# A change to a kernel

A Trainium2 kernel in raw Bass. Each change is traced through the code before it is run; then its result is given, and at the end why.

## The inputs

From the reference program:

~~~python
D_MODEL = 1024
BATCH = 1
SEQ = 256
DEPTH = 2
GRID_W = 64
ROPE_THETA = 10000.0
EPS = 1e-6
Q_BLOCK = 128
MLA_HEADS = 8
MLA_Q_LORA = 256
MLA_KV_LORA = 128
MLA_NOPE = 64
MLA_ROPE = 32
MLA_V = 64
MLA_QK = MLA_NOPE + MLA_ROPE
GQA_HEADS = 8
GQA_KV_HEADS = 2
GQA_HEAD_DIM = 64
POOL_WINDOWS = (2, 4, 8, 16)
POOL_GROUPS = 4
POOL_GROUP = 128
POOL_WIDTH = POOL_GROUPS * POOL_GROUP
N_BRANCH = 3
MLA_OUT = MLA_HEADS * MLA_V
GQA_OUT = GQA_HEADS * GQA_HEAD_DIM
D_FF = 2816
CONV_W = 3
IN_SIZES = (MLA_Q_LORA, MLA_KV_LORA, MLA_ROPE,
            GQA_HEADS * GQA_HEAD_DIM, GQA_KV_HEADS * GQA_HEAD_DIM, GQA_KV_HEADS * GQA_HEAD_DIM,
            POOL_WIDTH, N_BRANCH * D_MODEL)
IN_WIDTH = (MLA_Q_LORA + MLA_KV_LORA + MLA_ROPE
            + (GQA_HEADS + 2 * GQA_KV_HEADS) * GQA_HEAD_DIM
            + POOL_WIDTH + N_BRANCH * D_MODEL)
N_MIXERS = 4
HEAD_DIM = 64
N_HEADS = D_MODEL // HEAD_DIM
ROT_DIM = HEAD_DIM // 4
ROPE_THETA_2 = 500000.0
N_HEADS_DIL = 8
def setup_inputs(seed=0):
    out = dict(first_inputs(seed))
    for name, value in second_inputs(seed + 1).items():
        if name != "x":
            out[name + "_2"] = value
    return out
def setup_inputs(seed=0):
    import zlib
    import numpy as np
    out = dict(_drawn_inputs(seed))
    spreads = {}
    factors = {'mla_q_norm_g': 5.753,
     'mla_kv_norm_g': 3.21,
     'mla_q_head_g': 5.183,
     'mla_k_head_g': 4.9,
     'gqa_q_head_g': 5.758,
     'gqa_k_head_g': 5.49,
     'ffn_conv_b': 4.636,
     'g_ple_2': 30.18}
    for name, (base, spread) in spreads.items():
        noise = np.random.default_rng([zlib.crc32(name.encode()), seed]).standard_normal(out[name].shape)
        drawn = base * np.exp(spread * noise) if base else spread * noise
        out[name] = __import__('jax').numpy.asarray(drawn.astype(out[name].dtype))
    for name, factor in factors.items():
        out[name] = (out[name] * factor).astype(out[name].dtype)
    return out
~~~

## The kernel

This version passes the check below. Parts that the changes do not touch are left out, as marked.

~~~python
from contextlib import ExitStack
import numpy as np
import concourse.bass as bass
from concourse import mybir
F32 = mybir.dt.float32
F32R = mybir.dt.float32r
I32 = mybir.dt.int32
ALU = mybir.AluOpType
ACT = mybir.ActivationFunctionType
AXIS_X = mybir.AxisListType.X
P = 128
SEQ = 256
TT = SEQ // P
D = 1024
# ... lines 15 to 18 left out
MLA_QK = NOPE + ROPE
GQA_H, GQA_KV, HD = 8, 2, 64
# ... lines 21 to 29 left out
DIL_N = 2 * P + 2 * P
PLE = 256
GRID_W = 64
PANEL = 512
UNIT = 1024
# ... lines 35 to 44 left out
def panels_of(first, last, width=PANEL):
# ... lines 46 to 88 left out
SKEWED = 4
BY_HALVES = ("dil_out", "out")
def weight_units():
    units, loads, at = [], [], 0
    for name, layer, source, rows, panels in weight_plan():
        kts = rows // P
        own = []
        for n, panel in enumerate(panels):
# ... lines 97 to 100 left out
            for k0 in first + list(range(len(first), kts, step)):
                nk = 1 if k0 in first else min(step, kts - k0)
# ... lines 103 to 154 left out
def constants():
# ... lines 156 to 175 left out
    order, parts = dilated_order(), []
# ... lines 177 to 187 left out
KTS = {p[0]: p[3] // P for p in weight_plan()}
# ... lines 189 to 191 left out
STAGE_MIX, STAGE_FFN = (0, 2), (1, 3)
STAGE_SB, STAGE_DIL = 4, 7
STAGE_FF, STAGE_PLE = (5, 8), (6, 9)
# ... lines 195 to 228 left out
class Plan:
# ... lines 230 to 232 left out
        self.units, self.loads, self.total = weight_units()
# ... lines 234 to 250 left out
    def add(self, *step):
        self.steps.append(step)
    def after(self, units, what):
        self.due.append([units, what])
    def prefetch(self, n, last=None):
# ... lines 256 to 296 left out
        units = self.own_units(name, l)[:SKEWED]
# ... lines 298 to 336 left out
    def post_normed(self, g, name, l, units, into, take, extra, fill=None):
# ... lines 338 to 357 left out
        add = self.add
# ... lines 359 to 402 left out
    def first_pass(self, name, l):
        units = self.own_units(name, l)[-SKEWED:]
# ... lines 405 to 409 left out
    def mixing(self, l):
        g = STAGE_MIX[l]
        add = self.add
# ... lines 413 to 500 left out
        self.whole("out", l, None, SKEWED)
        units = self.first_pass("out", l)
# ... lines 503 to 509 left out
        turns, last = self.turns(g, 0), units[-1] + SKEWED
        self.cap = last - 2
# ... lines 512 to 515 left out
        self.cap = last - 1
# ... lines 517 to 522 left out
        self.cap = last
        self.late_low.add(last)
# ... lines 525 to 534 left out
        add("split_low", last)
        self.cap = last + 1
# ... lines 537 to 552 left out
    def stick_breaking(self):
        add, g, n_pairs = self.add, STAGE_SB, SB_H // 2
# ... lines 555 to 558 left out
        product = self.linear("sb_out", 0, None, SKEWED)
# ... lines 560 to 586 left out
    def second_ffn(self, l):
        add = self.add
# ... lines 589 to 594 left out
        self.whole("ff_out", l, self.y_panel(STAGE_PLE[l]), SKEWED + 1)
# ... lines 596 to 602 left out
            add("take_gate", l, panel)
            if l + 1 == DEPTH:
                add("store", panel)
            elif panel:
                self.half_done(STAGE_DIL, 1)
            else:
                self.after(2, lambda: self.half_done(STAGE_DIL, 0))
        self.post_normed(STAGE_PLE[l], "ff_out", l, self.first_pass("ff_out", l), "ple_gate", take_gate, (("keep", l),),
                         lambda: embed(1))
        if l + 1 < DEPTH:
            self.whole("ple_gate", l, take_gate)
            return
# ... lines 615 to 626 stand in the diff
        self.after(5, lambda: add("dil_scales"))
        def turn_late():
            if late:
                add("dil_turn", *late.pop())
        def take(panel):
            add("take_dt", panel // 2, panel % 2)
            turn_late()
            late.append((panel // 2, panel % 2))
        self.whole("dil_qk", 0, take)
        values = self.linear("dil_values", 0, lambda hp: add("take_dv", hp))
        product = self.own_units("dil_out", 0)
        next(values)
# ... lines 639 to 686 left out
        self.eng, self.own, self.n, self.met = eng, own, 0, {}
    def wait_ge(self, sem, value):
        if self.met.get(sem.name, 0) < value:
            self.met[sem.name] = value
            self.eng.wait_ge(sem, value)
# ... lines 692 to 707 left out
class Kernel:
# ... lines 709 to 711 left out
        self.units, self.loads = self.plan.units, self.plan.loads
        self.sems = {}
        self.memory()
    def sem(self, name):
        if name not in self.sems:
            self.sems[name] = self.ctx.enter_context(self.nc.semaphore(name))
        return self.sems[name]
    def at(self, *step):
        return self.plan.place[step]
    def panel_done(self, q, name, l, panel):
        q.wait_ge(self.sem("w_used"), self.plan.panel_end[name, l, panel])
# ... lines 723 to 727 left out
    def acc(self, name, panel, l=0):
# ... lines 729 to 731 left out
    def memory(self):
        sb = self.sb
        small = (("consts", N_HELD), ("stat", 320), ("minus_half", 32), ("cols", DEPTH * (N_FIRST_COLS + N_SECOND_COLS)),
                 ("rstd_row", SEQ), ("angles", 64), ("dil_tables", 4 * TT * DIL_ROT // 2))
        self.consts, self.stat, self.half, self.cols, self.r_row, self.angles, self.dil_tables = (
# ... lines 737 to 740 left out
        self.x = by_token(sb("residual", TT * D))
        self.junk = [sb(f"squares{i}", PANEL) for i in range(TT)]
        self.diag = self.junk[0][:, 0:TT * P]
        self.rows = sb("rows", D)
        self.raw = [sb(f"w_raw{i}", UNIT) for i in range(RAW_SLOTS)]
        self.wh = [sb(f"w_high{i}", UNIT, F32R) for i in range(SPLIT_SLOTS)]
        self.wl = [sb(f"w_low{i}", UNIT, F32R) for i in range(SPLIT_SLOTS)]
        first = by_part(sb("x_parts", 2 * DK * SEQ, F32R))
        self.scr = sb("scratch", 4 * UNIT)
        psum = self.ctx.enter_context(self.nc.psum_tensor("psum", [P, 8 * PANEL], F32))[:, :]
        self.bank = [psum[:, i * PANEL:(i + 1) * PANEL] for i in range(8)]
        self.slot = [psum[:, 2 * i * PANEL:2 * (i + 1) * PANEL] for i in range(4)]
        self.xn = self.y = by_token(self.scr[:, 0:TT * D])
        self.arriving = by_tile(self.scr[:, 0:DK * SEQ])
        self.mix, self.ffn, self.up_sums = [], [], []
        for l in range(DEPTH):
            self.mix.append(self.mixing_memory(l))
            with ExitStack() as ctx:
                self.ffn.append([by_tile(sb(f"ffn_{i}_{l}", FT * SEQ, F32R, ctx)) for i in ("high", "low")])
# ... lines 760 to 766 left out
        for l in range(DEPTH):
            with ExitStack() as ctx:
                a = [by_tile(sb(f"ff_{i}_{l}", D_FF_2 // P * SEQ, F32R, ctx)) for i in ("high", "low")]
                emb = by_tile(sb(f"ple_turned_{l}", PLE // P * SEQ, F32, ctx))
                e = [by_tile(sb(f"ple_{i}_{l}", 2 * SEQ, F32R, ctx)) for i in ("high", "low")]
                self.ff.append((a, emb, e, by_token(sb(f"ple_up_{l}", TT * D, F32, ctx))))
    def mixing_memory(self, l):
        m = {}
        with ExitStack() as ctx:
            sb = lambda name, floats, dt=F32: self.sb(f"{name}_{l}", floats, dt, ctx)
            m["gates"] = sb("gates", 3 * TT * D)
# ... lines 778 to 788 left out
            m["mixed"] = [by_tile(sb(f"mixed_{i}", DK * SEQ, F32R)) for i in ("high", "low")]
# ... lines 790 to 804 left out
    def stick_memory(self):
        with ExitStack() as ctx:
            sb = lambda name, floats, dt=F32: self.sb(name, floats, dt, ctx)
            self.sb_q, self.sb_k = by_tile(sb("sb_q", DK * SEQ)), by_tile(sb("sb_k", DK * SEQ))
            self.sb_v = by_token(sb("sb_v", TT * D))
            self.sb_out = [by_tile(sb(f"sb_out_{i}", DK * SEQ, F32R)) for i in ("high", "low")]
# ... lines 811 to 813 left out
            self.sb_fails = [[part(sb(f"sb_fail_{what}{i}", 2 * NZ, F32R)) for what in ("high", "low")] for i in range(2)]
# ... lines 815 to 817 left out
    def dilated_memory(self):
        with ExitStack() as ctx:
# ... lines 820 to 825 left out
            self.dil_out = [by_tile(sb(f"dil_out_{i}", 4 * SEQ, F32R)) for i in ("high", "low")]
# ... lines 827 to 838 left out
        at = DEPTH * N_FIRST_COLS + l * N_SECOND_COLS
# ... lines 840 to 849 left out
    def unit_view(self, held, u):
        return held[u["n"] % SPLIT_SLOTS][:, 0:u["w"] * u["nk"]]
# ... lines 852 to 860 left out
    def sync(self, eng):
        q = Queue(eng, None)
        dram, sem = self.dram, self.sem
# ... lines 864 to 869 left out
        for step in self.plan.steps:
# ... lines 871 to 903 left out
            elif kind == "load_positions":
                q.wait_ge(sem("w_used"), self.plan.panel_end["ffn_down", 1, 1])
# ... lines 906 to 911 left out
            elif kind == "load_ff":
                l, = key
                q.wait_ge(sem("y_added"), self.at("y_add", STAGE_FF[l], 1, 1))
                q.wait_ge(sem("w_used"), self.plan.panel_end["dil_out" if l else "sb_out", 0, 1])
# ... lines 916 to 918 left out
                              ).then_inc(sem("small_loaded"), 16)
            elif kind == "load_dil":
                q.wait_ge(sem("w_used"), self.plan.panel_end["ple_gate", 0, 1])
                q.wait_ge(sem("x_gated"), self.at("take_gate", 0, 1))
                eng.dma_start(self.rows, dram["second_rows"][1, 0].partition_broadcast(P)
                              ).then_inc(sem("gains_loaded"), 16)
                at = CONSTS["dil_add"][0]
                n = TT * (DIL_N + SEQ)
                eng.dma_start(self.dil_mask, dram["consts"][:, at:at + n]).then_inc(sem("masks_loaded"), 16)
            elif kind == "store":
                panel, = key
                q.wait_ge(sem("x_gated"), self.at("take_gate", DEPTH - 1, panel))
# ... lines 931 to 940 stand in the diff
        return to_order(out), got if len(got.shape) > 2 else in_order(got)
    def units_of(self, load):
        return max(u["n"] for u in self.units if u["load"] == load) + 1
    def operands(self, u):
        name, l = u["name"], u["layer"]
        if name in ("proj", "gates_early", "gates"):
            return self.features[STAGE_MIX[l]]
        if name == "up_q":
            return self.mix[l]["gqa_out"]
        if name == "up_kv":
            return [a[:, 2:3, :] for a in self.mix[l]["gqa_out"]]
        if name == "branch_gqa":
# ... lines 953 to 980 left out
    def operand_ready(self, q, u, k, t):
        name, l, sem, at = u["name"], u["layer"], self.sem, self.at
        if name in ("proj", "gates_early", "gates") and l == 0:
            q.wait_ge(sem("arrived_low"), k + 1)
        elif name in ("proj", "gates_early", "gates"):
            q.wait_ge(sem("features_low"), at("turn", STAGE_MIX[l], k // 2))
        elif name in ("up_q", "up_kv"):
            q.wait_ge(sem("lora_low"), at("lora", l, 1 if name == "up_kv" else 0))
        elif name in ("branch_gqa", "branch_mla"):
            q.wait_ge(sem("head_low"), at("head_out", l, (0 if name == "branch_gqa" else GQA_H // 2) + k // 2 * 2))
        elif name == "branch_pool":
            q.wait_ge(sem("pool_low"), at("pool_mix", l, k))
        elif name == "out":
            q.wait_ge(sem("merged_low"), at("merge", l, k // 2))
        elif name == "ffn_up":
            q.wait_ge(sem("tokens_low"), at("low_t", STAGE_FFN[l], t, k // 2))
        elif name == "ffn_down":
            q.wait_ge(sem("ffn_low"), at("ffn_split", l, k // 4))
        elif name in ("sb_in", "sb_values"):
            q.wait_ge(sem("features_low"), at("turn", STAGE_SB, k // 2))
        elif name == "sb_out":
            q.wait_ge(sem("sb_low"), at("sb_low", k))
        elif name in ("dil_qk", "dil_values"):
            q.wait_ge(sem("features_low"), at("turn", STAGE_DIL, k // 2))
        elif name == "dil_out":
            q.wait_ge(sem("dil_low"), at("dil_low", k))
        elif name == "ff_in":
            q.wait_ge(sem("tokens_low"), at("low_t", STAGE_FF[l], t, k // 2))
        elif name == "ff_out":
            q.wait_ge(sem("ff_low"), self.ff_panels(l, self.ff_panel(k)))
        elif name == "ple_up":
            q.wait_ge(sem("emb_low"), at("emb", l))
        elif name == "ple_gate":
            q.wait_ge(sem("tokens_low"), at("low_t", STAGE_PLE[l], t, k // 2))
    def tensor(self, eng):
        q = Queue(eng, None)
        sem, at, bank = self.sem, self.at, self.bank
        ident, ones = self.const("ident"), self.const("ones")
        free = {}
        def acquire(*banks):
            for b in banks:
                if b in free:
                    q.wait_ge(*free[b])
        def turn(out, src):
            return eng.transpose(out, src, ident)
        def turn_pairs(src, blocks, rows, banks, taken):
            for n in range(0, blocks, 2):
                b = banks[(n // 2) % len(banks)]
                acquire(b)
# ... lines 1030 to 1038 left out
        for step in self.plan.steps:
            kind, key = step[0], step[1:]
            if kind == "mm":
                u = self.units[key[0]]
                w, kts = u["w"], KTS[u["name"]]
                s = slot_of(u["name"], u["layer"], u["panel"])
                acc = self.slot[s]
                blocks = key[1:] or tuple(range(TT))
                high, low = self.operands(u)
                wh, wl = (self.unit_view(a, u).rearrange("p (k n) -> p k n", n=w) for a in (self.wh, self.wl))
# ... lines 1049 to 1051 left out
                if u["k0"] == 0 and len(blocks) == TT:
                    acquire(2 * s, 2 * s + 1)
                elif u["k0"] == 0:
                    acquire(2 * s + blocks[0])
                if by_feature and u["name"] in WIDE:
                    parts = self.wide_features(u)
                    for j in range(u["nk"]):
                        k = u["k0"] + j
                        self.operand_ready(q, u, k, blocks[-1])
                        for f in range(w // P):
                            eng.matmul(acc[:, f * PANEL:(f + 1) * PANEL], wh[:, j, f * P:(f + 1) * P],
                                       parts[:, k, :, :].rearrange("p s n -> p (s n)"), start=k == 0, stop=False,
                                       skip_group_check=True)
                    for j in range(u["nk"]):
                        k = u["k0"] + j
                        for f in range(w // P):
# ... lines 1068 to 1073 stand in the diff
                    self.operand_ready(q, u, k, blocks[-1])
                    end = k == kts - 1
                    if by_feature:
                        for f in range(w // P):
                            cut = slice(f * P, (f + 1) * P)
                            o = acc[:, f * SEQ:(f + 1) * SEQ]
                            eng.matmul(o, wh[:, j, cut], high[:, k, :], start=k == 0 and f % 2 == 0, stop=False,
                                       skip_group_check=True)
                            eng.matmul(o, wh[:, j, cut], low[:, k, :], start=False, stop=False, skip_group_check=True)
                            d = eng.matmul(o, wl[:, j, cut], high[:, k, :], start=False, stop=end,
                                           skip_group_check=True)
                    else:
                        for t in blocks:
                            cut = slice(t * P, (t + 1) * P)
                            o = acc[:, t * PANEL:t * PANEL + w]
                            eng.matmul(o, high[:, k, cut], wh[:, j, :], start=k == 0, stop=False,
                                       skip_group_check=True)
                            eng.matmul(o, high[:, k, cut], wl[:, j, :], start=False, stop=False,
                                       skip_group_check=True)
                            d = eng.matmul(o, low[:, k, cut], wh[:, j, :], start=False, stop=end,
                                           skip_group_check=True)
                if blocks[-1]:
                    d.then_inc(sem("w_used"), 1)
# ... lines 1097 to 1106 left out
            elif step in self.turned_panels():
# ... lines 1108 to 1112 left out
                acquire(2 * s, 2 * s + 1)
# ... lines 1114 to 1124 left out
            elif kind == "turn":
# ... lines 1126 to 1128 left out
                acquire(b)
# ... lines 1130 to 1135 left out
            elif kind == "turn_t":
# ... lines 1137 to 1143 left out
                acquire(b)
# ... lines 1145 to 1152 left out
            elif kind == "row":
                q.wait_ge(sem("consts_loaded"), 32)
                acquire(7)
# ... lines 1156 to 1161 left out
            elif kind == "lora":
# ... lines 1163 to 1166 left out
                acquire(b)
# ... lines 1168 to 1184 left out
            elif kind in ("mla_turn_k", "mla_turn_q"):
# ... lines 1186 to 1189 left out
                acquire(b)
# ... lines 1191 to 1196 left out
            elif kind == "scores":
# ... lines 1198 to 1212 left out
                for i in range(2):
                    acquire(4 + i)
# ... lines 1215 to 1219 left out
            elif kind == "p_turn":
                l, n = key
                for i in range(2):
                    prob = self.mix[l]["prob"][n % 2][i]
                    q.wait_ge(sem("p_normed"), 2 * (at("p_norm", l, n) - 1) + i + 1)
                    acquire(6 + i)
# ... lines 1226 to 1231 left out
            elif kind == "av":
# ... lines 1233 to 1235 left out
                for pair in (n, n + 1):
                    c = slice((pair - n) * SEQ, (pair - n + 1) * SEQ)
                    for kt in range(TT):
                        for i in range(2):
# ... lines 1240 to 1244 left out
                            d = eng.matmul(bank[6][HD * i:HD * i + HD, c], val,
                                           m["probt"][pair % 2][i][:, kt * SEQ:(kt + 1) * SEQ],
                                           start=kt == 0, stop=kt == TT - 1, skip_group_check=True)
                d.then_inc(sem("headed"), 1)
                free[6] = (sem("head_low"), at("head_out", l, n))
            elif kind == "pool_mix":
# ... lines 1251 to 1254 left out
                acquire(b)
# ... lines 1256 to 1258 left out
            elif kind == "merge":
# ... lines 1260 to 1262 left out
                acquire(b)
# ... lines 1264 to 1273 left out
            elif kind == "sb_a":
# ... lines 1275 to 1278 left out
                acquire(2 * b, 2 * b + 1)
                q.wait_ge(sem("sb_consts_ready"), 1)
                mask = self.sb_tri[:, 3:4, :].to_broadcast([P, 2, P])
                for i in range(2):
                    own = z[:, i, :].rearrange("p (c n) -> p c n", n=P)[:, 0:3:2, :]
                    eng.matmul(own, self.sb_tri[:, 2, :], mask, start=True, stop=False, skip_group_check=True)
                for i in range(2):
                    rows = slice(HD * i, HD * i + HD)
                    eng.matmul(z[:, i, 0:SEQ], self.sb_k[rows, j, 0:P], self.sb_q[rows, j, :], start=False, stop=True,
                               skip_group_check=True)
                    d = eng.matmul(z[:, i, SEQ:NZ], self.sb_k[rows, j, P:SEQ], self.sb_q[rows, j, P:SEQ], start=False,
                                   stop=True, skip_group_check=True)
                d.then_inc(sem("z_ready"), 1)
            elif kind == "sb_c":
# ... lines 1293 to 1295 left out
                for part, fail in enumerate(self.sb_fails[j % 2]):
                    q.wait_ge(sem(("fail_high_ready", "fail_low_ready")[part]), at("sb_b", j))
                    for i in range(2):
                        eng.matmul(z[:, i, 0:NZ], self.sb_tri[:, 0, :], fail[:, i, :], start=False, stop=True,
                                   skip_group_check=True)
                        d = eng.matmul(z[:, i, P:SEQ], self.sb_tri[:, 1, :], fail[:, i, SEQ:NZ], start=False, stop=True,
                                       skip_group_check=True)
                d.then_inc(sem("later_summed"), 1)
                free[2 * b] = free[2 * b + 1] = (sem("logit_ready"), at(*step))
            elif kind == "sb_d":
# ... lines 1306 to 1310 left out
                for i in range(2):
                    h = 2 * j + i
                    o = bank[b][HD * i:HD * i + HD, :]
                    eng.matmul(o[:, 0:SEQ], self.sb_v[:, 0, HD * h:HD * h + HD], w[:, i, 0:SEQ], start=True, stop=True,
                               skip_group_check=True)
# ... lines 1316 to 1325 left out
            elif kind == "dil_scales":
                order = self.dil_mask[:, TT * DIL_N:].rearrange("p (b n) -> p b n", b=TT)
# ... lines 1328 to 1360 left out
            elif kind == "dil_av":
# ... lines 1362 to 1369 left out
                blocks = [(0, 0), (0, 1), (1, t), (2, t)]
# ... lines 1371 to 1387 left out
        kind, key = step[0], step[1:]
# ... lines 1389 to 1406 left out
    def scalar(self, eng):
        q = Queue(eng, self.sem("act_step"))
        sem, at, bank, act = self.sem, self.at, self.bank, eng.activation
        r = [self.stat[:, 4 + t:5 + t] for t in range(TT)]
        def copy_pair(step, banks, rows, out, n, done, scale=1.0):
            q.wait_ge(sem("pair_turned"), self.plan.pair_end[step] - self.plan.pairs(step) + n + 1)
            b = banks[n % len(banks)]
            act(out[0:rows, 2 * n:2 * n + 2, :], bank[b][0:rows, :].rearrange("p (k s) -> p k s", k=2), ACT.Copy,
                scale=scale).then_inc(sem(done), 1)
        def split_high(out, got, done, scale=1.0):
            act(out, got, ACT.Copy, scale=scale).then_inc(sem(done), 1)
# ... lines 1418 to 1420 left out
        for step in self.plan.steps:
            kind, key = step[0], step[1:]
            if kind == "split":
# ... lines 1424 to 1427 left out
                if u["n"] >= SPLIT_SLOTS:
                    q.wait_ge(sem("w_used"), u["n"] - SPLIT_SLOTS + 1)
                act(self.unit_view(self.wh, u), raw, ACT.Copy).then_inc(sem("w_high"), 1)
            elif kind == "constants":
                q.wait_ge(sem("consts_loaded"), 32)
            elif kind == "arrive":
                k, = key
                q.wait_ge(sem(f"x_arrived{k // 2}"), 16)
                act(self.features[STAGE_MIX[0]][0][:, k, :], self.arriving[:, k, :], ACT.Copy,
                    scale=self.gain(STAGE_MIX[0])[:, k:k + 1]).then_inc(sem("arrived_high"), 1)
            elif kind == "turn":
# ... lines 1439 to 1441 left out
                for i in range(2):
                    k = 2 * j + i
                    out, got = self.tokens_of(g, self.features[g][0][:, k, :], bank[b][:, i * SEQ:(i + 1) * SEQ])
                    d = act(out, got, ACT.Copy, scale=gain[:, k:k + 1])
                d.then_inc(sem("features_high"), 1)
            elif kind == "turn_t":
# ... lines 1448 to 1451 left out
                for i in range(2):
                    k = 2 * part + i
                    d = act(self.features[g][0][:, k, t * P:(t + 1) * P], bank[b][:, i * P:(i + 1) * P], ACT.Copy,
                            scale=gain[:, k:k + 1])
                d.then_inc(sem("tokens_high"), 1)
            elif kind == "square_t":
# ... lines 1458 to 1461 left out
                act(self.junk[0], self.x[:, t, half * PANEL:(half + 1) * PANEL], ACT.Square,
                    accum_out=self.stat[:, 2 * half + t:2 * half + t + 1]).then_inc(sem("tokens_squared"), 1)
# ... lines 1464 to 1471 left out
            elif kind == "xn_t":
                g, t = key
                q.wait_ge(sem("tokens_r_ready"), at("rstd_t", g, t))
                act(self.xn[:, t, 0:PANEL], self.x[:, t, 0:PANEL], ACT.Copy, scale=r[t]).then_inc(sem("xn_first"), 1)
# ... lines 1476 to 1478 left out
            elif kind == "take_c":
# ... lines 1480 to 1483 left out
                for t in range(TT):
                    d = act(self.mix[l]["c"][:, t], a[:, t, 0:N_LORA + ROPE], ACT.Copy, scale=r[t])
                d.then_inc(sem("c_taken"), 1)
            elif kind == "take_gq":
                l, = key
                self.panel_done(q, "proj", l, 1)
                a = self.acc("proj", 1).rearrange("p (t h d) -> p t h d", t=TT, d=HD)
                for t in range(TT):
                    d = act(self.mix[l]["gqk"][:, t, 0:GQA_H, :], a[:, t], ACT.Copy, scale=r[t])
                d.then_inc(sem("gq_taken"), 1)
            elif kind == "take_gkv":
# ... lines 1495 to 1497 left out
                a = by_token(self.acc("proj", 2))
                for t in range(TT):
                    act(m["gqk"][:, t, GQA_H:, :], a[:, t, 0:n_k].rearrange("p (h d) -> p h d", d=HD), ACT.Copy,
                        scale=r[t])
                for t in range(TT):
                    d = act(m["gv"][:, t], a[:, t, n_k:2 * n_k], ACT.Copy, scale=r[t])
                d.then_inc(sem("gkv_taken"), 1)
            elif kind == "lora":
# ... lines 1506 to 1509 left out
                for i, k in enumerate((2,) if j else (0, 1)):
                    d = act(self.mix[l]["gqa_out"][0][:, k, :], bank[6 + j][:, i * SEQ:(i + 1) * SEQ], ACT.Copy,
                            scale=gain[:, k:k + 1])
# ... lines 1513 to 1525 left out
            elif kind == "mla_turn_q":
                l, p = key
                q.wait_ge(sem("m_q_turned"), at(*step))
                act(self.mix[l]["qk"][0:MLA_QK, 2 * p:2 * p + 2, :],
                    bank[5 if p else 4][0:MLA_QK, :].rearrange("p (k s) -> p k s", k=2), ACT.Copy,
                    scale=self.first_col(l, "q_head_g")[0:MLA_QK, :]).then_inc(sem("m_q_taken"), 1)
            elif kind == "take_mq":
# ... lines 1533 to 1536 left out
                act(flat[:, :, panel * PANEL:panel * PANEL + w], by_token(self.acc("up_q", panel))[:, :, 0:w],
                    ACT.Copy).then_inc(sem("mq_taken"), 1)
            elif kind == "take_mkv":
# ... lines 1540 to 1542 left out
                a = self.acc("up_kv", panel).rearrange("p (t h d) -> p t h d", t=TT, d=NOPE + MLA_V)
# ... lines 1544 to 1546 left out
            elif kind == "p_exp":
# ... lines 1548 to 1550 left out
                for i in range(2):
                    st, prob = self.head_stat(n, i), self.mix[l]["prob"][n % 2][i]
                    q.wait_ge(sem("max_ready"), 2 * (at("scores", l, n) - 1) + i + 1)
                    for t in range(TT):
                        c = slice(t * SEQ, (t + 1) * SEQ)
                        d = act(prob[:, c], bank[4 + i][:, c], ACT.Exp, bias=st[:, 2 + t:3 + t], scale=-1.0,
# ... lines 1557 to 1570 left out
            elif kind == "gate_sigmoid":
                l, b, i = key
                part = self.gate(l, b, i)
                q.wait_ge(sem("gates_taken"), at("take_gates", l, 5))
                act(part, part, ACT.Sigmoid).then_inc(sem("gate_ready"), 1)
# ... lines 1576 to 1584 left out
            elif kind == "conv_join":
# ... lines 1586 to 1589 left out
                act(self.up_sums[l][panel % 2], self.wide_parts(self.acc("ffn_up", panel))[1], ACT.Copy
                    ).then_inc(sem("low_copied"), 1)
            elif kind == "conv":
# ... lines 1593 to 1602 left out
                for f, ft in enumerate(fts):
                    d = act(o[:, f, :], up[:, f, :], ACT.Identity, scale=conv_w[:, 2 * FT + ft:2 * FT + ft + 1],
# ... lines 1605 to 1607 left out
            elif kind == "ffn_mult":
                l, pair = key
                n = min(PANEL, D_FF - pair * PANEL) * TT
                gate = self.conv_part(pair, 0)[:, 0:n]
                q.wait_ge(sem("conv_done"), at("conv", l, up_end(pair)))
                act(gate, gate, ACT.Silu).then_inc(sem("silu_done"), 1)
# ... lines 1614 to 1619 left out
            elif kind == "take_qk":
# ... lines 1621 to 1623 left out
                act(out, self.wide_parts(self.acc("sb_in", panel))[1], ACT.Copy).then_inc(sem("low_copied"), 1)
            elif kind == "take_v":
                panel, = key
                self.panel_done(q, "sb_values", 0, panel)
                a = by_token(self.acc("sb_values", panel))
                for t in range(TT):
                    d = act(self.sb_v[:, t, panel * PANEL:(panel + 1) * PANEL], a[:, t], ACT.Copy, scale=r[t])
# ... lines 1631 to 1637 left out
            elif kind == "sb_a":
# ... lines 1639 to 1646 left out
                q.step(act(soft, soft, ACT.Exp, scale=-1.0))
# ... lines 1648 to 1664 left out
            elif kind == "y_square":
# ... lines 1666 to 1670 left out
                act(self.junk[t], by_token(self.acc(name, panel, l))[:, t], ACT.Square,
                    accum_out=self.stat[:, 8 + 2 * panel + t:9 + 2 * panel + t]).then_inc(sem("y_squared"), 1)
            elif kind == "panel_tokens":
                l, = key
                self.panel_done(q, "ffn_up", l, 0)
                act(self.panel_tokens("ffn_up"), self.acc("ffn_up", 0), ACT.Copy).then_inc(sem("panel_taken"), 1)
# ... lines 1677 to 1685 left out
            elif kind == "take_ff":
# ... lines 1687 to 1691 left out
                act(by_tile(sq), self.wide_parts(self.acc("ff_in", panel, l))[1], ACT.Copy).then_inc(sem("low_copied"), 1)
# ... lines 1693 to 1704 left out
            elif kind == "take_up":
                l, panel = key
                self.panel_done(q, "ple_up", l, panel)
                act(self.ff[l][3][:, :, panel * PANEL:(panel + 1) * PANEL], by_token(self.acc("ple_up", panel, l)), ACT.Copy
                    ).then_inc(sem("up_taken"), 1)
            elif kind == "take_gate":
                l, panel = key
                self.panel_done(q, "ple_gate", l, panel)
                q.wait_ge(sem("r_kept"), at("keep", l))
                a = by_token(self.acc("ple_gate", panel, l))
                gate = by_token(self.scr[:, panel * UNIT:(panel + 1) * UNIT])
                q.wait_ge(sem("y_added"), at("y_add", STAGE_PLE[l], 1, 1))
                for t in range(TT):
                    act(gate[:, t, :], a[:, t, :], ACT.Sigmoid, scale=self.stat[:, 14 + t:15 + t]
                        ).then_inc(sem("gate_taken_half"), 1)
            elif kind == "last_gate":
# ... lines 1721 to 1730 stand in the diff
                self.panel_done(q, "dil_values", 0, hp)
                a = by_token(self.acc("dil_values", hp))
                for t in range(TT):
                    d = act(self.dil_v[:, :, t, hp * P:(hp + 1) * P],
                            a[:, t, 0:len(DIL) * P].rearrange("p (g n) -> p g n", g=len(DIL)), ACT.Copy,
                            scale=self.stat[:, 310 + t:311 + t])
                d.then_inc(sem("dv_taken"), 1)
            elif kind == "dil_scales":
                s = self.stat
                q.wait_ge(sem("dil_ordered"), 1)
                q.step(act(s[:, 310:312], bank[7][:, 0:TT], ACT.Copy))
                q.step(act(s[:, 312:314], bank[7][:, 0:TT], ACT.Copy, scale=HD ** -0.5))
                q.settle()
                act(s[:, 314:316], s[:, 312:314], ACT.Copy).then_inc(sem("dil_scaled"), 1)
            elif kind == "take_dt":
# ... lines 1746 to 1751 left out
                a = self.acc("dil_qk", panel).rearrange("p (t h d) -> p t h d", t=TT, d=HD)
                s = 310 if what else 312
                for t in range(TT):
                    d = act(self.dil_tok[what][:, t], a[:, t], ACT.Copy, scale=self.stat[:, s + t:s + t + 1])
# ... lines 1756 to 1759 left out
            elif kind == "dil_exp":
                u, = key
                st = self.stat[:, 128 + 16 * (u % 3):136 + 16 * (u % 3)]
                for i in range(2):
                    prob = self.dil_prob[u % 3][:, i * DIL_N:(i + 1) * DIL_N]
                    q.wait_ge(sem("dil_maxed"), 2 * (at(*step) - 1) + i + 1)
                    act(prob, prob, ACT.Exp, bias=st[:, i:i + 1], scale=-1.0, accum_out=st[:, 2 + i:3 + i]
# ... lines 1767 to 1777 left out
    def head_stat(self, n, i):
        at = 128 + 32 * (n % 2) + 16 * i
        return self.stat[:, at:at + 16]
    def head_stats(self, n):
        at = 128 + 32 * (n % 2)
        return self.stat[:, at:at + 32].rearrange("p (i n) -> p i n", i=2)
    def gate(self, l, b, panel):
        at = (2 * b + panel) * UNIT
        return self.mix[l]["gates"][:, at:at + UNIT]
    def merged(self, l, panel):
        return self.gate(l, 1, panel)
    def last_columns(self, half):
        return slice(half * PANEL // 2, (half + 1) * PANEL // 2)
    def conv_part(self, pair, value):
        at = (pair % 2) * 2 * UNIT + value * UNIT
# ... lines 1793 to 1800 left out
        at = 2 * (panel % 2) * UNIT
# ... lines 1802 to 1812 left out
        pair, value, half = UP_PANELS[panel]
# ... lines 1814 to 1816 left out
        at = value * FT + 4 * pair + 2 * half
# ... lines 1818 to 1820 left out
    def vector(self, eng):
        q = Queue(eng, self.sem("dve_step"))
        sem, at, bank = self.sem, self.at, self.bank
        tt, ts, stt, red = eng.tensor_tensor, eng.tensor_scalar, eng.scalar_tensor_tensor, eng.tensor_reduce
        def copy_pair(step, banks, rows, out, n, done, scale=1.0):
            q.wait_ge(sem("pair_turned"), self.plan.pair_end[step] - self.plan.pairs(step) + n + 1)
            b = banks[n % len(banks)]
            ts(out[0:rows, 2 * n:2 * n + 2, :], bank[b][0:rows, :].rearrange("p (k s) -> p k s", k=2), scale, None,
               ALU.mult).then_inc(sem(done), 1)
        def split_low(out, got, high, done, scale=1.0):
            stt(out, got, scale, high, ALU.mult, ALU.subtract).then_inc(sem(done), 1)
        def head_scale(tile, heads, width, l, summed):
# ... lines 1833 to 1837 left out
            red(self.stat[:, 16:16 + n].rearrange("p (t h) -> p t h", t=TT), sq, AXIS_X, ALU.add
                ).then_inc(sem(summed), 1)
        def rotate(tile, heads, rot, tables, outs, done):
# ... lines 1841 to 1850 left out
            for n, out in enumerate(outs):
                q.step(tt(out[:, :, :, 0:h], tmp[0], tmp[1], ALU.subtract))
                last = tt(out[:, :, :, h:rot], tmp[2], tmp[3], ALU.add)
                if n + 1 < len(outs):
                    q.step(last)
            last.then_inc(sem(done), 1)
        q.step(eng.memset(self.junk[1], 0.0))
        q.wait_ge(sem("first_loaded"), 16)
        for step in self.plan.steps:
            kind, key = step[0], step[1:]
            if kind == "split_low" or kind == "split" and key[0] not in self.plan.late_low:
                u = self.units[key[0]]
                size = u["w"] * u["nk"]
                raw = self.raw[u["load"] % RAW_SLOTS][:, u["from"]:u["from"] + size]
                q.wait_ge(sem("w_high"), u["n"] + 1)
                tt(self.unit_view(self.wl, u), raw, self.unit_view(self.wh, u), ALU.subtract
# ... lines 1867 to 1869 left out
            elif kind == "arrive":
                k, = key
                high, low = self.features[STAGE_MIX[0]]
                q.wait_ge(sem("arrived_high"), k + 1)
                stt(low[:, k, :], self.arriving[:, k, :], self.gain(STAGE_MIX[0])[:, k:k + 1], high[:, k, :], ALU.mult,
                    ALU.subtract).then_inc(sem("arrived_low"), 1)
            elif kind == "turn":
# ... lines 1877 to 1879 left out
                for i in range(2):
                    k = 2 * j + i
                    low, got = self.tokens_of(g, self.features[g][1][:, k, :], bank[b][:, i * SEQ:(i + 1) * SEQ])
                    high, _ = self.tokens_of(g, self.features[g][0][:, k, :], got)
                    d = stt(low, got, gain[:, k:k + 1], high, ALU.mult, ALU.subtract)
                d.then_inc(sem("features_low"), 1)
            elif kind == "square":
# ... lines 1887 to 1890 left out
                else:
                    q.wait_ge(sem("w_used"), 1)
                c = slice(half * PANEL, (half + 1) * PANEL)
                eng.tensor_tensor_reduce(self.junk[1], self.x[:, 1, c], self.x[:, 1, c], 1.0, 0.0, ALU.mult, ALU.add,
                                         self.stat[:, 2 * half + 1:2 * half + 2]).then_inc(sem("squared_odd"), 1)
            elif kind == "rstd":
                g, = key
                s = self.stat
# ... lines 1899 to 1901 left out
                stt(s[:, 2:4], s[:, 2:4], 1.0 / D, s[:, 0:2], ALU.mult, ALU.add).then_inc(sem("mean_whole"), 1)
            elif kind == "low_t":
                g, t, part = key
                b, gain = token_bank(g, t, part), self.gain(g)
                high, low = self.features[g]
                c = slice(t * P, (t + 1) * P)
                q.wait_ge(sem("tokens_high"), at("turn_t", g, t, part))
                for i in range(2):
                    k = 2 * part + i
                    d = stt(low[:, k, c], bank[b][:, i * P:(i + 1) * P], gain[:, k:k + 1], high[:, k, c], ALU.mult,
                            ALU.subtract)
                d.then_inc(sem("tokens_low"), 1)
            elif kind == "residual_t":
# ... lines 1915 to 1918 left out
                a = by_token(self.acc("out", panel))
                tt(self.x[:, t, c], self.x[:, t, c], a[:, t], ALU.add).then_inc(sem("tokens_added"), 1)
            elif kind == "rstd_t":
                g, t = key
                s = self.stat
                q.wait_ge(sem("tokens_squared"), at("square_t", g, t, 1))
                q.wait_ge(sem("tokens_mean_ready"), at("mean_t", g, t))
                stt(s[:, 2 + t:3 + t], s[:, 2 + t:3 + t], 1.0 / D, s[:, t:t + 1], ALU.mult, ALU.add
                    ).then_inc(sem("tokens_mean_whole"), 1)
            elif kind == "xn_t":
                g, t = key
                q.wait_ge(sem("tokens_r_ready"), at("rstd_t", g, t))
                ts(self.xn[:, t, PANEL:D], self.x[:, t, PANEL:D], self.stat[:, 4 + t:5 + t], None, ALU.mult
                   ).then_inc(sem("xn_second"), 1)
            elif kind == "diag":
                g = key[0]
                q.wait_ge(sem("r_ready"), at("rstd", g))
                for t in range(TT):
                    d = ts(self.diag[:, t * P:(t + 1) * P], self.const("ident"), self.stat[:, 4 + t:5 + t], None,
# ... lines 1938 to 1951 left out
            elif kind == "c_norm_a":
                l, = key
                c = self.mix[l]["c"]
                sq, st = by_token(self.scr[:, 0:TT * N_LORA]), self.stat[:, 300:304]
# ... lines 1956 to 1961 left out
            elif kind == "c_norm_b":
                l, = key
                c, rr = self.mix[l]["c"], self.stat[:, 304:308]
# ... lines 1965 to 1969 left out
            elif kind == "lora":
# ... lines 1971 to 1973 left out
                high, low = self.mix[l]["gqa_out"]
# ... lines 1975 to 2042 left out
            elif kind == "take_gates":
# ... lines 2044 to 2048 left out
                gate, acc = by_token(self.gate(l, b, i)), by_token(self.acc(name, p))
# ... lines 2050 to 2071 left out
            elif kind == "head_out":
                l, n = key
                high, low = self.mix[l]["gqa_out" if n < GQA_H // 2 else "mla_out"]
# ... lines 2075 to 2077 left out
            elif kind == "pool_mix":
                l, n = key
                high, low = self.features[STAGE_MIX[l]]
# ... lines 2081 to 2083 left out
            elif kind == "gated":
                l, b, panel = key
                name, _ = self.taken_panel(step)
                gate, total = (by_token(a) for a in (self.gate(l, b, panel), self.merged(l, panel)))
                acc = by_token(self.acc(name, panel))
# ... lines 2089 to 2100 left out
            elif kind == "merge":
                l, i = key
                high, low = self.mix[l]["mixed"]
                ks = slice(2 * i, 2 * i + 2)
                q.wait_ge(sem("merged_high"), at(*step))
                tt(low[:, ks, :], by_tile(bank[4 + i]), high[:, ks, :], ALU.subtract).then_inc(sem("merged_low"), 1)
# ... lines 2107 to 2115 left out
            elif kind == "conv_join":
# ... lines 2117 to 2119 left out
                tt(up, self.wide_parts(self.acc("ffn_up", panel))[0], up, ALU.add).then_inc(sem("joined"), 1)
# ... lines 2121 to 2142 left out
            elif kind == "ffn_mult":
                l, pair = key
                n = min(PANEL, D_FF - pair * PANEL) * TT
                gate, val = self.conv_part(pair, 0)[:, 0:n], self.conv_part(pair, 1)[:, 0:n]
                q.wait_ge(sem("silu_done"), at(*step))
                q.wait_ge(sem("conv_done"), at("conv", l, up_end(pair)))
                tt(gate, gate, val, ALU.mult).then_inc(sem("ffn_multiplied"), 1)
            elif kind == "ffn_split":
# ... lines 2151 to 2153 left out
                high, low = self.ffn[l]
# ... lines 2155 to 2168 left out
            elif kind == "sb_b":
# ... lines 2170 to 2172 left out
                high, low = self.sb_fails[j % 2]
# ... lines 2174 to 2180 left out
                tt(low, fail, high, ALU.subtract).then_inc(sem("fail_low_ready"), 1)
# ... lines 2182 to 2199 left out
            elif kind == "y_gain":
# ... lines 2201 to 2203 left out
                order = [STAGE_FF[0], STAGE_PLE[0], STAGE_FF[1], STAGE_PLE[1]]
                q.wait_ge(sem("gains_loaded"), 16 * (order.index(g) + 1))
# ... lines 2206 to 2214 left out
            elif kind == "ff_tokens":
                l, = key
                a, acc = by_token(self.ff_parts(0)[0]), by_token(self.acc("ff_in", 0, l))
# ... lines 2218 to 2225 left out
            elif kind == "take_ff" and key[1] == 0:
                l, panel = key
                high, low = self.ff[l][0]
# ... lines 2229 to 2241 left out
            elif kind == "ff_square":
# ... lines 2243 to 2245 left out
                high, low = self.ff[l][0]
                tt(low[:, ks, :], by_tile(sq), high[:, ks, :], ALU.subtract).then_inc(sem("ff_low"), 1)
            elif kind == "emb":
                l, = key
                high, low = self.ff[l][2]
                q.wait_ge(sem("emb_high"), at(*step))
                tt(low, self.ff[l][1], high, ALU.subtract).then_inc(sem("emb_low"), 1)
            elif kind == "take_gate":
                l, panel = key
                c = slice(panel * PANEL, (panel + 1) * PANEL)
                gate = by_token(self.scr[:, panel * UNIT:(panel + 1) * UNIT])
# ... lines 2257 to 2263 left out
            elif kind == "last_gate":
                t, half = key
                l, c = DEPTH - 1, self.last_columns(half)
                gate, x = by_token(self.scr[:, UNIT:2 * UNIT])[:, t, c], self.x[:, t, PANEL:D][:, c]
                q.wait_ge(sem("up_taken"), at("take_up", l, 1))
                q.wait_ge(sem("last_sigmoid"), at(*step))
                q.step(tt(gate, gate, self.ff[l][3][:, t, PANEL:D][:, c], ALU.mult))
                q.settle()
                tt(x, x, gate, ALU.add).then_inc(sem("last_gated"), 1)
# ... lines 2273 to 2309 left out
            elif kind == "dil_low":
                j, = key
                q.wait_ge(sem("dil_high"), at("dil_split", j))
                high, low = (in_order(a[:, j, :]) for a in self.dil_out)
                split_low(low, to_order(bank[7][:, 0:SEQ]), high, "dil_low")
    def wide_parts(self, acc):
        acc = by_part(acc)
# ... lines 2317 to 2319 left out
        before = {"ffn_up": l * up, "sb_in": DEPTH * up + 1, "ff_in": DEPTH * up + 8 + 14 * l}
# ... lines 2321 to 2361 left out
    def gpsimd(self, eng):
        q = Queue(eng, self.sem("pool_step"))
        sem, at = self.sem, self.at
# ... lines 2365 to 2372 left out
        for step in self.plan.steps:
            kind, key = step[0], step[1:]
            if kind == "mean":
# ... lines 2376 to 2378 left out
                ts(s[:, 0:2], s[:, 0:2], 1.0 / D, EPS, ALU.mult, ALU.add).then_inc(sem("mean_ready"), 1)
            elif kind == "mean_t":
                g, t = key
                q.wait_ge(sem("tokens_squared"), at("square_t", g, t, 0))
                ts(s[:, t:t + 1], s[:, t:t + 1], 1.0 / D, EPS, ALU.mult, ALU.add).then_inc(sem("tokens_mean_ready"), 1)
# ... lines 2384 to 2390 left out
            elif kind == "y_mean":
                g, t = key
                q.wait_ge(sem("y_squared"), at("y_square", g, t, 0))
                ts(s[:, 8 + t:9 + t], s[:, 8 + t:9 + t], 1.0 / D, EPS, ALU.mult, ALU.add).then_inc(sem("y_mean_ready"), 1)
# ... lines 2395 to 2404 left out
            elif kind == "pads":
                l, = key
                pp = self.mix[l]["pp"]
                if l:
                    q.wait_ge(sem("w_used"), self.plan.panel_end["ffn_down", l - 1, 1])
# ... lines 2410 to 2429 left out
    def window_sums(self, q, eng, l):
# ... lines 2431 to 2435 left out
        for n in range(1, POOL_G):
            d = 2 ** (n - 1)
            lo, hi = 2 * d, pw - 2 * d + 1
            last = tmp[(n - 1) % 2]
# ... lines 2440 to 2477 left out
    units, loads, total = weight_units()
# ... lines 2479 to 2482 left out
    for n, (at, size) in enumerate(loads):
# ... lines 2484 to 2512 left out
def kernel(**inputs):
# ... lines 2514 to 2522 left out
    got = run_bass_kernel_spmd(nc, [{"in_" + n: a for n, a in arrays.items()}], core_ids=[0]).results[0]["out"]
    return np.asarray(got).reshape(1, SEQ, D)
~~~

## The check

Each version is built for the chip and then run in the instruction-level simulator with its race detector on. The run must end, and the outputs must be finite and agree with the reference within bounds. A version can fail by a data race, a semaphore race, a deadlock, NaN or inf, wrong values, a read of memory that it has not written, or a refusal by the build. The simulator fills memory that was never written with NaN and refuses most reads of bytes that still belong to an earlier tile. The race detector takes semaphore waits and drains, with what follows from them, as order. Queue order serves between TensorE's matmuls and transposes, except in the row-tile case below; on another engine it does not order a compute instruction's write after an earlier compute instruction's read, whatever the distance. It also counts as data races, when nothing orders them, two engines on one PSUM bank and 32-partition quadrant, reads included; two matmuls from different row tiles of one tiling mode into one bank and quadrant; and two Pool instructions in which different Q7 cores both read or both write the same 16 partitions, the cores being counted from each operand's start partition. A wait on an engine's compute instruction covers its earlier compute instructions. Most reads of SBUF or PSUM bytes last written under another tensor's name are refused, padding included.

## Change 1, to the kernel above

~~~diff
--- before.py
+++ after.py
@@ -615,12 +615,14 @@
         units = self.first_pass("ple_gate", l)
         add("last_gate", 0, 0)
         add("last_gate", 0, 1)
-        add("last_store", 0)
+        add("last_store", 0, 0)
+        add("last_store", 0, 1)
         self.second_pass(units, {})
         self.panel_end["ple_gate", l, 1] = self.n_used
         add("last_gate", 1, 0)
+        add("last_store", 1, 0)
         add("last_gate", 1, 1)
-        add("last_store", 1)
+        add("last_store", 1, 1)
     def dilated(self):
         add, late = self.add, []
         add("load_dil")
@@ -931,10 +933,11 @@
                 c = slice(panel * PANEL, (panel + 1) * PANEL)
                 eng.dma_start(out[:, :, c], self.x[:, :, c]).then_inc(sem("out_stored"), 16)
             elif kind == "last_store":
-                t, = key
-                q.wait_ge(sem("last_gated"), self.at("last_gate", t, 1))
-                eng.dma_start(out[:, t, PANEL:D], self.x[:, t, PANEL:D]).then_inc(sem("out_stored"), 16)
-        q.wait_ge(sem("out_stored"), 48)
+                t, half = key
+                c = self.last_columns(half)
+                q.wait_ge(sem("last_gated"), self.at("last_gate", t, half))
+                eng.dma_start(out[:, t, PANEL:D][:, c], self.x[:, t, PANEL:D][:, c]).then_inc(sem("out_stored"), 16)
+        q.wait_ge(sem("out_stored"), 80)
     def tokens_of(self, g, out, got):
         if g != STAGE_DIL:
             return out, got
@@ -1068,6 +1071,28 @@
                             d = eng.matmul(acc[:, f * PANEL:f * PANEL + SEQ], wl[:, j, f * P:(f + 1) * P],
                                            high[:, k, :], start=False, stop=k == kts - 1, skip_group_check=True)
                     d.then_inc(sem("w_used"), 1)
+                    continue
+                last = u["n"] - len(self.units) + SKEWED
+                if last >= 0 and blocks == (1,):
+                    if last == 0:
+                        acquire(7)
+                    tiles = range(u["nk"])
+                    order = ([(half, (j,)) for j in tiles for half in range(2)] if last < SKEWED - 1 else
+                             [(half, tiles) for half in range(2)])
+                    for half, js in order:
+                        c = self.last_columns(half)
+                        o = bank[7][:, c] if half else acc[:, PANEL:2 * PANEL][:, c]
+                        for j in js:
+                            k = u["k0"] + j
+                            self.operand_ready(q, u, k, 1)
+                            eng.matmul(o, high[:, k, P:SEQ], wh[:, j, c], start=k == 0, stop=False, skip_group_check=True)
+                            eng.matmul(o, high[:, k, P:SEQ], wl[:, j, c], start=False, stop=False, skip_group_check=True)
+                            d = eng.matmul(o, low[:, k, P:SEQ], wh[:, j, c], start=False, stop=k == kts - 1,
+                                           skip_group_check=True)
+                        if last == SKEWED - 1:
+                            d.then_inc(sem("w_used"), 1)
+                    if last < SKEWED - 1:
+                        d.then_inc(sem("w_used"), 1)
                     continue
                 for j in range(u["nk"]):
                     k = u["k0"] + j
@@ -1721,10 +1746,13 @@
                 t, half = key
                 l, c = DEPTH - 1, self.last_columns(half)
                 self.tokens_done(q, "ple_gate", l, 1, t)
+                if (t, half) == (1, 1):
+                    q.wait_ge(sem("w_used"), len(self.units) + 1)
                 q.wait_ge(sem("r_kept"), at("keep", l))
                 a = by_token(self.acc("ple_gate", 1, l))
                 gate = by_token(self.scr[:, UNIT:2 * UNIT])
-                act(gate[:, t, c], a[:, t, c], ACT.Sigmoid, scale=self.stat[:, 14 + t:15 + t]
+                got = bank[7][:, c] if (t, half) == (1, 1) else a[:, t, c]
+                act(gate[:, t, c], got, ACT.Sigmoid, scale=self.stat[:, 14 + t:15 + t]
                     ).then_inc(sem("last_sigmoid"), 1)
             elif kind == "take_dv":
                 hp, = key
~~~

### Trace

1. The hunks in order.
- Plan: `last_store` takes `(t, half)`; four stores instead of two, with `last_store 1 0` placed between the two `last_gate` steps of t = 1.
- Sync: each store covers `last_columns(half)` of `x[:, t, PANEL:D]`, waits on `last_gated` at `at("last_gate", t, half)`; the final `out_stored` wait goes from 48 to 80.
- TensorE: a new branch for the last `SKEWED` units with `blocks == (1,)`; half 0 goes to `acc[:, PANEL:2*PANEL][:, 0:256]`, half 1 to `bank[7][:, 256:512]`; `acquire(7)` at `last == 0`; `w_used` is raised twice in the last unit.
- ScalarE: `last_gate (1, 1)` waits `w_used >= len(self.units) + 1` and reads `bank[7][:, c]`.

2. `out_stored`. The old 48 is three DMAs: two `last_store` and one `store`. In the last layer the code after `return` bypasses `whole("ple_gate", l, take_gate)`, and 48 implies `store` fires for panel 0 only. The new count is 1 + 4 = 5 DMAs, 5 × 16 = 80. The single wait is for the full total, so the Trainium skill's warning in "DMA: Bandwidth & Descriptors" about DMAs in flight sharing one semaphore does not apply: 80 needs every increment.

3. Store waits. VectorE raises `last_gated` once per `last_gate` step on `tt(x, x, gate, ALU.add)`, and uses `at(*step)` for `last_sigmoid`, so `at` counts 1 to 4 for (0,0), (0,1), (1,0), (1,1). Each store waits for the add that writes exactly its columns. Does store (1,0) overlap the later write of (1,1)? It reads columns 512 to 767 of token block 1, the write covers 768 to 1023. The DRAM ranges are disjoint likewise, with runs of 256 floats.

4. Which steps enter the branch. With N = `len(self.units)`, `last = n - N + 4` is 0 to 3 for units N-4 to N-1. `first_pass` takes `own_units(name, l)[-SKEWED:]`, and the last-layer `ple_gate` ends the plan, so these are its last four units. `ple_gate` has 8 k-tiles; with w = 512 and `UNIT` = 1024, nk = 2 gives four units for panel 1, k0 = 0, 2, 4, 6. The unit-splitting lines are partly left out. The first pass has `blocks == (0,)` and keeps the old path.

5. Accumulation flags. Let s be the slot, so t = 1 lives in bank 2s+1.
- last = 0: order is (0,(0,)), (1,(0,)), (0,(1,)), (1,(1,)). At k = 0 half 0 starts in bank 2s+1 and half 1 starts in bank 7.
- last = 1 and 2: k = 2,3 and 4,5, no start flag.
- last = 3: half 0 takes k = 6, 7, then half 1 takes k = 6, 7.

Does one `start` clear the other group's bits? The Trainium skill's "PSUM — Partial Sum Buffer" states that a first matmul clears the bits of its whole bank on the quadrants written. The groups are safe if 2s+1 is not 7, and t = 0 in bank 2s is safe if s is not 3 for the same reason. `slot_of` is left out. Banks 4 to 7 carry the `p_turn` transposes, `scores` and `dil_scales`, and `acquire(7)` is written apart from `acquire(2 * s + blocks[0])`. No printed line puts this panel in slot 3. Each half sums all eight k-tiles with three products each. The outputs are [128, 256] fp32 inside one bank, and `wh[:, j, c]` has a unit step.

6. `w_used` counts. The first pass does not increment, since `if blocks[-1]` is false for (0,). Each unit gave one increment before, total N, and `panel_end["ple_gate", l, 1] = self.n_used` is N. Now units N-4, N-3 and N-2 give N-3, N-2 and N-1. The last unit gives N on the final matmul of half 0 and N+1 on the final matmul of half 1. One engine raises the semaphore, and the Trainium skill's "TensorE: Matmul & The Clock Gate" states that matmuls start and end in program order, so every value has one producer.

7. ScalarE (1,0). `tokens_done(q, "ple_gate", l, 1, t)` is left out; for t = 1 the plan's `panel_end` of N is the value the diff context sets just before the step. At N all writes to bank 2s+1 are complete, because in the last unit half 0 runs both tiles first. ScalarE reads `a[:, 1, 0:256]` while TensorE still writes half 1. Is that two engines on one bank? The remaining three-by-two matmuls target bank 7, so the banks differ under step 5.

8. ScalarE (1,1). `q.wait_ge(sem("w_used"), len(self.units) + 1)` is met by the last matmul into bank 7. The read `bank[7][:, 256:512]` is the range written, under the same `psum` tensor. Columns 256 to 511 of bank 2s+1 are no longer written and no longer read. Shapes agree: `gate[:, t, c]` and `got` are both [128, 256]. VectorE's `last_gate` touches only SBUF.

9. Other waits on N. The `split` waits use `u["n"] - SPLIT_SLOTS + 1`, below N, and those increments still sit on the last matmul of their units. No split follows the last unit, so raising N before half 1 has read `wh` and `wl` frees nothing. `take_gate` for panel 0 waits on an earlier value.

10. Earlier users of bank 7. Could a ScalarE or VectorE read of bank 7 be unordered against the first write at k = 0? `acquire(7)` waits on `free[7]` as left by the last TensorE step that recorded a reader. Printed users are `dil_scales` and `dil_low`; the latter is covered by `operand_ready` for `dil_out`, which waits on `dil_low`. The candidates in the last stage are `turn_t` (bank from `token_bank`) and `take_up` (bank from `slot_of`), whose `free` lines are left out. For `turn_t`, the last VectorE read is `low_t`, which follows `tokens_high`; `operand_ready` waits `tokens_low` at `low_t(STAGE_PLE[l], t, k // 2)`, and panel 0 of `ple_gate` has already waited on these for all k before panel 1 begins. After the branch starts only `last_gate` and `last_store` steps follow, so nothing else enters bank 7.

11. `operand_ready(q, u, k, 1)` matches the old `blocks[-1]` = 1, and `high[:, k, P:SEQ]` equals the old `cut` for t = 1. The weight-ready waits stand before the branch. The added waits form no cycle: the sync queue waits on VectorE, VectorE on ScalarE, ScalarE on TensorE, and N+1 is reached.

12. Weighing. No printed line yields a fault: the counts 80 and N+1 are exact, and the start flags fall in separate banks. The riskiest new access is the TensorE write into bank 7, closed by `acquire(7)` against earlier readers and by the wait for `len(self.units) + 1` against the new reader. The remaining doubt is the unprinted `slot_of`, which would give a bank conflict if it returned 3. The forecast is a pass.

Verdict before the run: it passes the check (chance of passing: 85 in 100).

### Result

The version passed the check.

## Why change 1 passed

A near version failed with a data race:

~~~text
PsumBankConflict: PSUM bank conflict (core 0): Activation READ(psum) and the earlier PE WRITE(psum) both use PSUM bank 5, partitions 0-31, and nothing orders them: the earlier instruction is PE instruction #7451 and engine Activation is only synchronized with PE instructions through #7445.
Prior Instruction I-9512 :  PE Matmult out=[dt.float32@psum_set+2816:[[4096, 128], [1, 256]]] in=[dt.float32r@w_high1_set+768:[[1024, 128], [1, 256]], dt.float32r@x_parts_next_set+3968:[[4096, 128], [1, 128]]] start_tensor_calc=False stop_tensor_calc=True tile_size=(128, 128) tile_position=(0, 0)  update:S[w_used]++1
[cut]
~~~

From that version to this one:

~~~diff
--- before.py
+++ after.py
@@ -1073,15 +1073,24 @@
                     d.then_inc(sem("w_used"), 1)
                     continue
-                if u["n"] == len(self.units) - 1 and blocks == (1,):
-                    for half in range(2):
+                last = u["n"] - len(self.units) + SKEWED
+                if last >= 0 and blocks == (1,):
+                    if last == 0:
+                        acquire(7)
+                    tiles = range(u["nk"])
+                    order = ([(half, (j,)) for j in tiles for half in range(2)] if last < SKEWED - 1 else
+                             [(half, tiles) for half in range(2)])
+                    for half, js in order:
                         c = self.last_columns(half)
-                        o = acc[:, PANEL:2 * PANEL][:, c]
-                        for j in range(u["nk"]):
+                        o = bank[7][:, c] if half else acc[:, PANEL:2 * PANEL][:, c]
+                        for j in js:
                             k = u["k0"] + j
                             self.operand_ready(q, u, k, 1)
-                            eng.matmul(o, high[:, k, P:SEQ], wh[:, j, c], start=False, stop=False, skip_group_check=True)
+                            eng.matmul(o, high[:, k, P:SEQ], wh[:, j, c], start=k == 0, stop=False, skip_group_check=True)
                             eng.matmul(o, high[:, k, P:SEQ], wl[:, j, c], start=False, stop=False, skip_group_check=True)
                             d = eng.matmul(o, low[:, k, P:SEQ], wh[:, j, c], start=False, stop=k == kts - 1,
                                            skip_group_check=True)
+                        if last == SKEWED - 1:
+                            d.then_inc(sem("w_used"), 1)
+                    if last < SKEWED - 1:
                         d.then_inc(sem("w_used"), 1)
                     continue
@@ -1743,5 +1752,6 @@
                 a = by_token(self.acc("ple_gate", 1, l))
                 gate = by_token(self.scr[:, UNIT:2 * UNIT])
-                act(gate[:, t, c], a[:, t, c], ACT.Sigmoid, scale=self.stat[:, 14 + t:15 + t]
+                got = bank[7][:, c] if (t, half) == (1, 1) else a[:, t, c]
+                act(gate[:, t, c], got, ACT.Sigmoid, scale=self.stat[:, 14 + t:15 + t]
                     ).then_inc(sem("last_sigmoid"), 1)
             elif kind == "take_dv":
~~~

The weakest place is ScalarE's `last_gate (1, 0)`, released by the first of two `w_used` increments in the last unit while TensorE still writes half 1. Two engines on one bank and quadrant collide even on disjoint columns, and the check counts such a pair as a data race. The line `o = bank[7][:, c] if half else acc[:, PANEL:2 * PANEL][:, c]` puts half 1 in another bank, and `got = bank[7][:, c] if (t, half) == (1, 1)` follows it there.

The near version kept both halves in `acc[:, PANEL:2 * PANEL]`. The prior matmul I-9512 writes `psum_set+2816`, which is 5 × 512 + 256: bank 5, columns 256 to 511, half 1. It carries `stop_tensor_calc=True` and `w_used++1`. ScalarE was synchronized through #7445, and #7451 lies six matmuls later, two k-tiles of three products: exactly half 1. The reader is not printed; it is likely the sigmoid of (1, 0) on `a[:, t, c]`.

In the original kernel that read was likely protected by one increment per unit, after all columns; `tokens_done` is left out. Bank 5 means slot 2, so bank 7 is a separate bank and both `start=k == 0` groups keep their bits. A chip run is not run.

The trace in hindsight. The forecast was right. Step 7 decided it: the read of half 0 overlaps TensorE writes only into bank 7. Two side remarks are wrong without touching the verdict. Step 10 gives `dil_scales` and `dil_low` as the printed users of bank 7, but `row` (`acquire(7)`), `p_turn` (`acquire(6 + i)`) and `lora` (`bank[6 + j]`) are printed too. Step 5 ties the safety of t = 0 to s not being 3, but bank 2s is even and is never bank 7. Step 5 rested on the left-out `slot_of`; the near version's message places this accumulator in bank 5, so s = 2 and the doubt about slot 3 is settled. Step 4 inferred nk = 2; the six-instruction gap from #7445 to #7451 confirms it for the last unit. Step 7 assumed that the left-out `tokens_done` waits for N, which the synchronization through #7445 supports. Step 2 inferred a single `store`, and step 10 rested on left-out `free` lines and `token_bank`; the pass settles both for the simulator only.

To carry over. When an accumulation is split by columns so that a reader starts early, compute the PSUM bank of the part still being written and of the part being read. Disjoint columns in one bank and quadrant do not separate two engines.
